# A change to a kernel

A Trainium2 kernel in Tile. Each change is traced through the code before it is run; then its result is given, and at the end why.

## The inputs

From the reference program:

~~~python
D_MODEL = 1024
BATCH = 1
SEQ = 1024
DEPTH = 1
D_MIX = 2 * D_MODEL
D_SSM = D_MIX // 2
SSM_HEAD_DIM = 64
SSM_HEADS = D_SSM // SSM_HEAD_DIM
SSM_GROUPS = 2
SSM_HEADS_PER_GROUP = SSM_HEADS // SSM_GROUPS
D_STATE = 128
D_CONV = 5
CHUNK = 128
D_XBC = D_SSM + 2 * SSM_GROUPS * D_STATE
D_ATTN = D_MIX - D_SSM
ATTN_HEADS = 8
ATTN_HEAD_DIM = D_ATTN // ATTN_HEADS // 2
ATTN_V_DIM = 2 * ATTN_HEAD_DIM
Q_BLOCK = 128
D_IN_PROJ = D_SSM + D_XBC + 2 * SSM_HEADS + 4 * D_ATTN
ALPHA = (2.0 * DEPTH) ** 0.25
BETA = (8.0 * DEPTH) ** -0.25
LN_EPS = 1e-5
RMS_EPS = 1e-5
kernel_name = "hybrid_ssd_diffattn_deepnorm_encoder"
_first_inputs = setup_inputs
_narrow_inputs = setup_inputs
~~~

The reference program's inputs, by name, type and shape:

~~~text
x: float32 [1, 1024, 1024]
ln_emb_g: float32 [1024]
ln_emb_b: float32 [1024]
w_in: float32 [1, 1024, 6688]
conv_w: float32 [1, 5, 1536]
conv_b: float32 [1, 1536]
A_log_fwd: float32 [1, 16]
A_log_bwd: float32 [1, 16]
dt_bias_fwd: float32 [1, 16]
dt_bias_bwd: float32 [1, 16]
D_skip: float32 [1, 16]
ssm_norm_g: float32 [1, 1024]
lambda_q1: float32 [1, 64]
lambda_k1: float32 [1, 64]
lambda_q2: float32 [1, 64]
lambda_k2: float32 [1, 64]
subln_g: float32 [1, 128]
w_out: float32 [1, 2048, 1024]
ln_g: float32 [1, 1024]
ln_b: float32 [1, 1024]
~~~

## The kernel

This version passes the check below. Parts that the changes do not touch are left out, as marked.

~~~python
import math
from contextlib import ExitStack
import concourse.bass as bass
import concourse.tile as tile
from concourse import mybir
from concourse.masks import make_identity
from concourse._compat import with_exitstack
F32 = mybir.dt.float32
F32R = mybir.dt.float32r
F16 = mybir.dt.float16
U32 = mybir.dt.uint32
AF = mybir.ActivationFunctionType
ALU = mybir.AluOpType
PSUM = bass.MemoryType.PSUM
DRAM = bass.MemoryType.DRAM
S = 1024
D = 1024
KB = 8
NCH = 8
NB = 52
Z0, X0, DT0 = 0, 1024, 2560
Q0, K0, V0, G0 = 2592, 3616, 4640, 5664
EPS = 1e-5
ALPHA = 2.0 ** 0.25
MARGIN = 0.8
def col_bcast(ap, n):
    return ap.unsqueeze(len(ap.shape)).broadcast_to(list(ap.shape) + [n])
def _tiles(args):
    return [a.tensor.name for a in args if hasattr(a, "tensor")]
def _width(ap):
    n = 1
    for s in ap.shape[1:]:
        n *= s
    return n
class Loom:
    def __init__(self, tc):
        self.tc = tc
        self.free = {}
        self.ready = {}
        self.used = {}
        self.by = {}
        self.busy = {}
        self.held = set()
        self.lanes = []
        self.count = 0
# ... lines 46 to 62 left out
    def slot(self, key, start, cost):
        busy = self.busy.setdefault(key, [])
        i = len(busy)
        while i and busy[i - 1][1] > start:
            i -= 1
        while i < len(busy) and busy[i][0] - start < cost:
            start = max(start, busy[i][1])
            i += 1
        busy.insert(i, (start, start + cost))
        del busy[:-300]
        return start
    def add(self, gen, rank, margin=MARGIN):
        self.lanes.append([0.0, rank, self.count, gen, None, margin])
        self.count += 1
    def run(self, until=None):
        while self.lanes and not (until and until()):
            now = self.free.get("PE", 0.0)
            best = None
            for ln in self.lanes:
                if ln[4] is not None and not ln[4]():
                    continue
                k = (max(ln[0], now), ln[1], ln[2])
                if best is None or k < best[0]:
                    best = (k, ln)
            ln = best[1]
            ln[4] = None
            try:
                w = next(ln[3])
            except StopIteration:
                self.lanes.remove(ln)
                continue
            if w is None:
                ln[0] = 0.0
            elif callable(w):
                ln[0], ln[4] = 0.0, w
            else:
                ln[0] = ln[5] + max(self.ready.get(t, 0.0) for t in _tiles(w if isinstance(w, tuple) else (w,)))
class Engine:
    def __init__(self, loom, engine, key, cost, pinned=False):
        self.loom, self.engine, self.key, self.cost, self.pinned = loom, engine, key, cost, pinned
    def __getattr__(self, op):
        f = getattr(self.engine, op)
        def call(*args, **kw):
            r = f(*args, **kw)
            if self.pinned:
                self.loom.tc.keep_in_program_order(r)
            args = list(args)
            out = kw.pop("out") if "out" in kw else args.pop(0)
            outs = [out] + ([kw.pop("accum_out")] if "accum_out" in kw else [])
            ins = [a for a in args + list(kw.values()) if hasattr(a, "shape")]
            func = next((a for a in args if isinstance(a, AF)), kw.get("op"))
            self.loom.note(self.key, self.cost(op, out, ins, func), _tiles(outs), _tiles(ins))
            return r
        return call
class Pool:
    def __init__(self, loom, pool, under=(), fifo=True):
        self.loom, self.pool, self.rings, self.fifo = loom, pool, {}, fifo
        self.base = max([0.0] + [max(loom.ready.get(t, 0.0), loom.used.get(t, 0.0))
                                 for p in under for ring in p.rings.values() for t in ring])
    def tile(self, shape, dtype, name, tag=None, bufs=1):
        t = self.pool.tile(list(shape), dtype, name=name, tag=tag or name, bufs=bufs)
        ring = self.rings.setdefault(tag or name, [])
        if len(ring) == bufs:
            last = {o: max(self.loom.ready.get(o, 0.0), self.loom.used.get(o, 0.0)) for o in ring}
            old = ring[0] if self.fifo else min(ring, key=lambda o: (o in self.loom.held, last[o]))
            ring.remove(old)
            self.loom.ready[t.name] = last[old]
        else:
            self.loom.ready[t.name] = self.base
        ring.append(t.name)
        return t
def _pe_cost(op, out, ins, func=None):
    n = _width(out)
    if op == "transpose":
        return 0.107
    if ins[0].dtype == F32R:
        return max(0.107, n * 0.000417 + 0.003)
    return max(0.214, n * 0.00167)
def _dve_cost(op, out, ins, func=None):
    n = _width(out)
    if op == "reciprocal":
        return 0.06 + n * 0.0083
    if op in ("bn_stats", "tensor_reduce"):
        return 0.06 + _width(ins[0]) * 0.00105
    fast = op in ("tensor_scalar", "tensor_copy") and ins[0].space != PSUM
    return 0.07 + n * (0.00055 if fast else 0.00105)
_table = {AF.Silu: "silu", AF.Exp: "exp", AF.Ln: "exp"}
def _act_cost(op, out, ins, func=None, state=[None]):
    cost = 0.12 + _width(out) * 0.00083
    table = _table.get(func, state[0])
    if table != state[0]:
        state[0] = table
        cost += 1.3
    return cost
def _pool_cost(op, out, ins, func=None):
    if op == "tensor_scalar":
        return 0.07 + _width(out) * 0.001
    return 0.07 + _width(out) * (0.00225 if func is not ALU.pow else 0.4)
def _dma_cost(op, out, ins, func=None):
    return 0.05 + out.shape[0] * _width(out) * 4 / 300e3
# ... lines 163 to 170 left out
):
    nc = tc.nc
    loom = Loom(tc)
    T = Engine(loom, nc.tensor, "PE", _pe_cost, pinned=True)
    V = Engine(loom, nc.vector, "DVE", _dve_cost)
    A = Engine(loom, nc.scalar, "ACT", _act_cost)
    P = Engine(loom, nc.gpsimd, "POOL", _pool_cost)
    VO = Engine(loom, nc.vector, "DVE", _dve_cost, pinned=True)
    AO = Engine(loom, nc.scalar, "ACT", _act_cost, pinned=True)
    SP = Engine(loom, nc.sync, "DMA", _dma_cost)
    x, out = x[0], out[0]
    w_in, w_out, conv_w = w_in[0], w_out[0], conv_w[0]
    def open_pool(stack, name, under=(), **kw):
        return Pool(loom, stack.enter_context(tc.tile_pool(name=name, bufs=1, **kw)), under, kw.get("space") != PSUM)
    const = open_pool(ctx, "const")
# ... lines 186 to 190 left out
    def bank(shape=(128, 512)):
        return pm.tile(shape, F32, name="bk", bufs=4)
    def dma(dst, src):
        SP.dma_start(dst, src)
    def transpose(dst, src, n=128):
        T.transpose(dst, src, ident[:n, :n])
    ident = const.tile([128, 128], F32, name="ident")
    make_identity(nc, ident)
    ones = const.tile([128, 128], F32, name="ones")
    P.memset(ones, 1.0)
    ones_r = const.tile([128, 128], F32R, name="ones_r")
    V.tensor_copy(ones_r, ones)
    mhalf = const.tile([128, 1], F32, name="mhalf")
    P.memset(mhalf, -0.5)
    dist = const.tile([128, 1920], F16, name="dist")
    cols = const.tile([128, 104], F32, name="cols")
    bro = const.tile([128, 80], F32, name="bro")
    neg_lam = const.tile([128, 1], F32, name="neg_lam")
    c_eg, c_eb, c_cw, c_cb, c_sg, c_sub = 0, 8, 16, 76, 88, 96
    a_log, dt_bias, d_skip = bro[:, 0:32], bro[:, 32:64], bro[:, 64:80]
    mv = [const.tile([128, 2], F32, name=f"mv{b}") for b in range(NCH)]
    rstd = [const.tile([128, 1], F32, name=f"rstd{b}") for b in range(NCH)]
    h_hi = [[hp.tile([128, 512], F32R, name=f"hh{h}_{k}") for k in range(KB)] for h in range(2)]
    h_lo = [[hp.tile([128, 512], F32R, name=f"hl{h}_{k}") for k in range(KB)] for h in range(2)]
    h_done = [0, 0]
    h_used = [0, 0]
    def stage_w(col, i, pool, bufs):
        st = pool.tile([128, 4, 128], F32, name="wst", bufs=bufs)
        return st, w_in[512 * i:512 * i + 512, col:col + 128].rearrange("(k p) n -> p k n", p=128)
    def places_w():
        return [wp.tile([128, 4, 128], F32R, name=n, bufs=4) for n in ("whi", "wlo")]
    def split_w(st, hi, lo, act=A):
        act.copy(hi, st)
        P.tensor_sub(lo, st, hi.bitcast(F32))
        return hi, lo
    class Block:
        def __init__(self, col, evac, when=None, after=None):
            self.col, self.evac, self.when, self.after = col, evac, when, after
            self.w, self.begun = [], 0
            self.pair = self.last = False
# ... lines 231 to 286 left out
    y_dram = [dr.tile([128, 16, 128], F32, name=f"yd{k}") for k in range(8)]
    acs_dr = [dr.tile([16, NCH, 128], F32, name=f"acs_d{d}") for d in range(2)]
    zd = [dr.tile([NCH, 128, 512], F32, name=f"zd{g}") for g in range(2)]
# ... lines 290 to 292 left out
    s_p = open_pool(sx, "s_p", space=PSUM)
    sp = open_pool(sx, "sp")
    late = {}
    def sbank(shape=(128, 512)):
        return s_p.tile(shape, F32, name="sb", bufs=4)
    sel = sp.tile([64, 32], F32, name="sel")
    V.tensor_add(sel, ident[0:64, 0:32], ident[0:64, 32:64])
    dts, acs, nacs, ef, dec, wend = [
        sp.tile([128, 2, NCH, 16], F32, name=n) for n in ("dts", "acs", "nacs", "ef", "dec", "wend")]
    an = sp.tile([128, 32], F32, name="an")
    class Group:
        def __init__(self):
            self.x_done = 0
            self.bc = {}
            self.z_done = 0
            self.fwd = 0
            self.diag = [0, 0]
            self.gate = self.started = 0
            self.prepared = False
            self.q = []
    G = [Group(), Group()]
    conv_turn = [0, 0]
    def conv_block(b, when, dst_of, after):
        hold = {}
        def evac(half, ps):
            if half == 0:
                raw = hold["raw"] = g0p.tile([128, S + 4], F32, name="raw", bufs=2)
                P.memset(raw[:, 0:2], 0.0)
                P.memset(raw[:, S + 2:S + 4], 0.0)
            A.copy(hold["raw"][:, 2 + 512 * half:514 + 512 * half], ps)
        def tap(k):
            return cols[:, c_cw + 12 * k + b:c_cw + 12 * k + b + 1]
# ... lines 325 to 340 left out
        queue.append(Block(X0 + 128 * b, evac, when, lambda: loom.add(conv(), 3)))
    def to_tokens(src, put):
        for half in range(2):
            pt = bank((128, 4, 128))
            yield (src, pt)
            for j in range(4):
                c = 4 * half + j
                transpose(pt[:, j, :], src[:, 128 * c:128 * c + 128])
            put(half, pt)
    def bc_block(g, name, when=None):
        def after(dst):
            G[g].bc[name] = dst
            return
            yield
        conv_block((8 if name == "b" else 10) + g, when,
                   lambda: sp.tile([128, S], F32, name=name + "_ch"), after)
    def x_block(g, j, when=None):
        gr = G[g]
        def dst():
            if j == 0:
                gr.xt = [(late["yl"] if g else g0p).tile([128, 4, 512], F32, name=f"xt{h}")
                         for h in range(2)]
            return g0p.tile([128, S], F32, name="xc")
        def after(xc):
            yield from to_tokens(
                xc, lambda half, pt: A.copy(gr.xt[half][:, :, 128 * j:128 * j + 128], pt))
            gr.x_done += 1
        conv_block(4 * g + j, when, dst, after)
    def z_block(g, j, when=None):
        def evac(half, ps):
            zr = late["sq"].tile([128, 512], F32, name="zr", bufs=2)
            A.copy(zr, ps)
            def tail():
                pt = bank((128, 4, 128))
                yield (zr, pt)
                for i in range(4):
                    transpose(pt[:, i, :], zr[:, 128 * i:128 * i + 128])
                zs = late["sq"].tile([128, 4, 128], F32, name="zs", tag="zr", bufs=2)
                A.activation(zs, pt, AF.Silu)
                dma(zd[g][4 * half:4 * half + 4, :, 128 * j:128 * j + 128].rearrange("c p n -> p c n"), zs)
                G[g].z_done += 1
            loom.add(tail(), 2)
        queue.append(Block(Z0 + 512 * g + 128 * j, evac, when))
    with tc.tile_pool(name="dp", bufs=1) as dp_, tc.tile_pool(name="p0", bufs=1) as p0_:
        dp, p0 = Pool(loom, dp_), Pool(loom, p0_)
        rows = p0.tile([128, 128], F32, name="rows")
        P.memset(rows, 0.0)
        P.iota(dist, pattern=[[-1, 1920]], base=896, channel_multiplier=1,
               allow_small_or_imprecise_dtypes=True)
        up = dp.tile([128, 128], F32, name="up")
        low = dp.tile([128, 128], F32, name="low")
        up_i = sp.tile([128, 128], U32, name="up_i")
        wd = dp.tile([128, KB, 32], F32, name="wd")
        wd2 = dp.tile([128, KB, 64], F32R, name="wd2")
        dtc = dp.tile([64, S], F32, name="dtc")
        sm = [dp.tile([128, 2, NCH, 16], F32, name=f"sm{i}") for i in range(4)]
        xn = {}
        def load_x(b):
            xn[b] = p0.tile([128, D], F32, name="xb", bufs=8)
            dma(xn[b], x[128 * b:128 * b + 128, :])
        nmr = [p0.tile([128, 1], F32, name=f"nmr{b}") for b in range(NCH)]
        def row_stats(b):
            st = p0.tile([128, 2, 6], F32, name="st", bufs=4)
            for j in range(2):
                VO.bn_stats(st[:, j, :], xn[b][:, 512 * j:512 * j + 512])
            VO.bn_aggr(mv[b], st)
            ve = p0.tile([128, 1], F32, name="ve", bufs=4)
            P.tensor_scalar(ve, mv[b][:, 1:2], EPS, 1.0, op0=ALU.add, op1=ALU.mult)
            P.tensor_tensor(rstd[b], ve, mhalf, op=ALU.pow)
            P.tensor_scalar(nmr[b], mv[b][:, 0:1], rstd[b], -1.0, op0=ALU.mult, op1=ALU.mult)
        def row_norm(b, eng, t=slice(0, D)):
            if eng is VO:
                VO.tensor_scalar(xn[b][:, t], xn[b][:, t], mv[b][:, 0:1], rstd[b],
                                 op0=ALU.subtract, op1=ALU.mult)
            else:
                AO.activation(xn[b][:, t], xn[b][:, t], AF.Identity, scale=rstd[b], bias=nmr[b])
        def load_rows():
            for r, src in ((c_eg, ln_emb_g), (c_eb, ln_emb_b)):
                dma(rows[r:r + 8, :], src.rearrange("(k p) -> k p", p=128))
            for r, src in ((c_cb, conv_b[0]), (c_sg, ssm_norm_g[0]), (c_sub, subln_g[0])):
                n = src.shape[0] // 128
                dma(rows[r:r + n, :], src.rearrange("(k p) -> k p", p=128))
            dma(rows[c_cw:c_cw + 60, :], conv_w.rearrange("t (k p) -> (t k) p", p=128))
        def to_channels():
            for half in range(2):
                for kk in range(0, KB, 4):
                    pts = [sbank() for _ in range(4)]
                    for js in ((0, 1, 2), (3,)):
                        for k in range(kk, kk + 4):
# ... lines 430 to 436 left out
                            t = p0.tile([128, 512], F32, name="ht", bufs=4)
# ... lines 438 to 457 left out
        def lambdas():
            lq = dp.tile([128, 4, 64], F32, name="lq")
            for i, src in enumerate((lambda_q1, lambda_k1, lambda_q2, lambda_k2)):
                dma(lq[:, i, :], src[0].partition_broadcast(128))
            lp = dp.tile([128, 2, 64], F32, name="lp")
            ls = dp.tile([128, 2], F32, name="ls2")
            V.tensor_mul(lp[:, 0, :], lq[:, 0, :], lq[:, 1, :])
            V.tensor_mul(lp[:, 1, :], lq[:, 2, :], lq[:, 3, :])
            V.tensor_reduce(ls, lp, axis=mybir.AxisListType.X, op=ALU.add)
            A.activation(ls, ls, AF.Exp)
            V.tensor_sub(ls[:, 0:1], ls[:, 0:1], ls[:, 1:2])
            V.tensor_scalar(neg_lam, ls[:, 0:1], 0.8 - 0.6, -1.0, op0=ALU.add, op1=ALU.mult)
        def steps_lane():
            for half in range(2):
                ps = bank()
                for k in range(KB):
# ... lines 474 to 476 left out
                    T.matmul(ps[0:64], wd2[:, k, :], h_hi[half][k], start=(k == 0), stop=False)
                    T.matmul(ps[0:64], wd2[:, k, :], h_lo[half][k], start=False, stop=(k == KB - 1))
                A.copy(dtc[:, 512 * half:512 * half + 512], ps[0:64])
            P.affine_select(out=up, in_=ones, pattern=[[1, 128]], compare_op=ALU.is_ge,
                            fill=0.0, base=0, channel_multiplier=-1)
            P.affine_select(out=low, in_=ones, pattern=[[-1, 128]], compare_op=ALU.is_ge,
                            fill=0.0, base=0, channel_multiplier=1)
            VO.tensor_copy(up_i, up)
            for i, src in enumerate((A_log_fwd, A_log_bwd, dt_bias_fwd, dt_bias_bwd, D_skip)):
                dma(bro[:, 16 * i:16 * i + 16], src[0].partition_broadcast(128))
            lambdas()
            pt = bank()
            yield (dtc, pt)
            for c in range(NCH):
                T.matmul(pt[:, 32 * c:32 * c + 32], dtc[:, 128 * c:128 * c + 128], sel,
                         start=True, stop=True)
            u, e, z, p = sm
            for d in range(2):
# ... lines 495 to 535 left out
            row = dp.tile([128, 2, 128], F32, name="acs_row")
            V.tensor_copy(row, pt[:, 0:256].rearrange("p (d l) -> p d l", d=2))
            for d in range(2):
                for c in range(NCH):
                    dma(acs_dr[d][:, c, :], row[16 * c:16 * c + 16, d, :])
            late["steps"] = True
        for name in ("b", "c"):
            bc_block(0, name)
        load_x(0)
        load_x(1)
        load_rows()
        load_x(2)
        load_x(3)
        dma(wd, w_in[:, DT0:DT0 + 32].rearrange("(k p) n -> p k n", p=128))
        queue[0].pair = True
        first = []
        for i in range(2):
            for b in queue[:2]:
                st, src = stage_w(b.col, i, p0, 4)
                dma(st, src)
                first.append((b, st))
        for b in range(4, 8):
            load_x(b)
        row_stats(0)
        row_stats(1)
        row_norm(0, AO)
        ptc = bank()
        transpose(ptc[:, 0:128], rows)
        row_norm(1, AO)
        row_stats(2)
        row_stats(3)
        row_norm(2, AO)
        AO.copy(cols, ptc[:, 0:104])
        row_norm(3, VO, slice(0, 512))
        row_norm(3, AO, slice(512, D))
        AO.copy(wd2[:, :, 0:32], wd)
        VO.tensor_sub(wd2[:, :, 32:64], wd, wd2[:, :, 0:32].bitcast(F32))
        for b, st in first[:2]:
            b.w.append(split_w(st, *places_w(), act=AO))
        first = first[2:]
        loom.add(to_channels(), 1)
# ... lines 577 to 582 left out
    yl = late["yl"] = open_pool(sx, "yl", (dp, p0))
    sq = late["sq"] = open_pool(sx, "sq", (dp, p0))
    def ssd(g):
        gr = G[g]
        hs = slice(8 * g, 8 * g + 8)
        cb = []
        env = {}
        def heads(t):
            return t.rearrange("p (h e) -> p h e", h=8)
        def states():
            yield lambda: gr.x_done == 4 and len(gr.bc) == 2
            xt, b_ch, c_ch = gr.xt, gr.bc["b"], gr.bc["c"]
            b_tok = yl.tile([128, NCH, 128], F32, name="b_tok")
            yt = env["yt"] = [yl.tile([128, 4, 512], F32, name=f"yt{h}") for h in range(2)]
            H = [yl.tile([128, 512], F32, name=f"H{d}") for d in range(2)]
            yield from to_tokens(b_ch, lambda half, pt: A.copy(b_tok[:, 4 * half:4 * half + 4, :], pt))
            dg = yl.tile([128, NCH], F32, name="dg")
            dc = yl.tile([128, NCH, 8], F32, name="dc")
            for half in range(2):
                pt = bank((128, 4, 128))
                yield (c_ch, pt)
                for j in range(4):
                    t = slice(128 * (4 * half + j), 128 * (4 * half + j) + 128)
                    T.matmul(pt[:, j, :], b_ch[:, t], c_ch[:, t], start=True, stop=True)
                m = yl.tile([128, 4, 128], F32, name="cb", bufs=2)
                A.copy(m, pt)
                cb.append(m)
                tm = sq.tile([128, 4, 128], F32, name="tmd", tag="tm", bufs=2)
                V.tensor_mul(tm, pt, ident.unsqueeze(1).broadcast_to([128, 4, 128]))
                V.tensor_reduce(dg[:, 4 * half:4 * half + 4], tm, axis=mybir.AxisListType.X, op=ALU.add)
            gr.prepared = True
            V.tensor_mul(dc, dts[:, 1, :, hs], col_bcast(dg, 8))
            V.tensor_add(dc, dc, d_skip[:, hs].unsqueeze(1).broadcast_to([128, NCH, 8]))
            def start_y(c, eng):
                eng.tensor_mul(heads(yt[c // 4][:, c % 4, :]), heads(xt[c // 4][:, c % 4, :]),
                               col_bcast(dc[:, c, :], 64))
                gr.started += 1
            for c in range(7, 3, -1):
                start_y(c, V if c % 2 else P)
            for d in (1, 0):
                order = range(NCH) if d == 0 else range(NCH - 1, -1, -1)
                for i, c in enumerate(order):
                    xc, yc = xt[c // 4][:, c % 4, :], yt[c // 4][:, c % 4, :]
                    if d == 1 and c < 4:
                        start_y(c, V if c % 2 else P)
                    if i < NCH - 1:
                        xw = sq.tile([128, 512], F32, name="xw", bufs=2)
                        V.tensor_mul(heads(xw), heads(xc), col_bcast(wend[:, d, c, hs], 64))
                    if i > 0:
                        po = sbank()
                        yield (H[d], po)
                        T.matmul(po, c_ch[:, 128 * c:128 * c + 128], H[d], start=True, stop=True)
                        efc = col_bcast(ef[:, d, c, hs], 64)
                        if i < NCH - 1:
                            P.tensor_mul(heads(H[d]), heads(H[d]), col_bcast(dec[:, d, c, hs], 64))
                        tm = sq.tile([128, 512], F32, name="tm", tag="tm", bufs=2)
                        V.tensor_mul(heads(tm), heads(po), efc)
                        P.tensor_add(yc, yc, tm)
                    if i < NCH - 1:
                        pss = sbank()
                        yield (xw, pss)
                        T.matmul(pss, b_tok[:, c, :], xw, start=True, stop=True)
                        if i == 0:
                            A.copy(H[d], pss)
                        else:
                            yield (H[d], pss)
                            V.tensor_add(H[d], H[d], pss)
                    gr.fwd += 1 - d
        order = [(1, h) for h in range(4)] + [(0, h) for h in range(8)] + [(1, h) for h in range(4, 8)]
        def maps():
            loaded = []
            def load():
                half, h = order[len(loaded)]
                t = [sq.tile([128, 4, 128], F32, name="t1", bufs=2),
                     sq.tile([128, 4, 128], F32, name="t2", bufs=3)]
                for d in range(2):
                    dma(t[d], acs_dr[d][8 * g + h:8 * g + h + 1, 4 * half:4 * half + 4, :]
                        .rearrange("o c l -> (o c) l").partition_broadcast(128))
                loaded.append(t)
            yield lambda: late.get("sq") is not None
            load()
            yield lambda: len(cb) == 2
            for n, (half, h) in enumerate(order):
                yield lambda: sum(gr.diag) + 2 > n
                if n + 1 < len(order):
                    load()
                cs = slice(4 * half, 4 * half + 4)
                hh = 8 * g + h
                t1, t2 = loaded[n]
                yield (t1, t2)
                for j in range(4):
                    A.activation(t1[:, j, :], t1[:, j, :], AF.Identity,
                                 bias=nacs[:, 0, 4 * half + j, hh:hh + 1])
                V.tensor_add(t2, t2, col_bcast(nacs[:, 1, cs, hh], 128))
                yield t1
                V.copy_predicated(t2, up_i.unsqueeze(1).broadcast_to([128, 4, 128]), t1)
                A.activation(t2, t2, AF.Exp)
                gr.q.append((half, h, t2))
        def diag():
            for _ in order:
                yield lambda: bool(gr.q)
                half, h, t2 = gr.q.pop(0)
                yield lambda: gr.started >= (4 if half else 8)
                yield t2
                V.tensor_mul(t2, t2, cb[half])
                py = bank((128, 4, 64))
                yield (t2, py)
                for j in range(4):
                    T.matmul(py[:, j, :], t2[:, j, :], gr.xt[half][:, j, 64 * h:64 * h + 64],
                             start=True, stop=True)
                yo = env["yt"][half][:, :, 64 * h:64 * h + 64]
                V.tensor_add(yo, yo, py)
                gr.diag[half] += 1
        def gate():
            gz = {}
            def load(c):
                gz[c] = sq.tile([128, 512], F32, name="gz", bufs=2)
                dma(gz[c], zd[g][c])
            yield lambda: gr.z_done == 8
            load(0)
            load(1)
            for c in range(NCH):
                half = c // 4
                yield lambda: gr.diag[half] == 8 and gr.fwd > c
                y = env["yt"][half][:, c % 4, :]
                ms = sq.tile([128, 1], F32, name="ms", bufs=2)
                V.tensor_mul(y, y, gz[c])
                A.activation(gz[c], y, AF.Square, accum_out=ms)
                if c + 2 < NCH:
                    load(c + 2)
                V.tensor_scalar(ms, ms, 1.0 / 512, EPS, op0=ALU.mult, op1=ALU.add)
                P.tensor_tensor(ms, ms, mhalf, op=ALU.pow)
                yield ms
                V.tensor_scalar(y, y, ms, None, op0=ALU.mult)
                pt = bank((128, 4, 128))
                yield (y, pt)
                for b in range(4):
                    transpose(pt[:, b, :], y[:, 128 * b:128 * b + 128])
                ys = sq.tile([128, 4, 128], F32, name="ys", tag="tm", bufs=2)
                V.tensor_mul(ys, pt, col_bcast(cols[:, c_sg + 4 * g:c_sg + 4 * g + 4], 128))
                dma(y_dram[c][:, 4 * g:4 * g + 4, :], ys)
                gr.gate += 1
        for rank, lane in enumerate((states, diag, maps, gate)):
            loom.add(lane(), 4 + rank / 8)
    for j in range(4):
        z_block(0, j)
    for j in range(4):
        x_block(1, j)
    bc_block(1, "b", lambda: G[0].prepared)
    bc_block(1, "c", lambda: G[0].fwd == NCH)
    for j in range(4):
        z_block(1, j)
    ssd(0)
    loom.run(lambda: G[0].gate == NCH and G[1].x_done == 4 and len(G[1].bc) == 2)
# ... lines 737 to 741 left out
    def exp_table():
        tc.keep_in_program_order(nc.scalar.preload_act_table_set("natural_log_exp_and_others"))
    class Head:
        def __init__(self, h):
            self.pool = lambda: ep if h % 2 == 0 else att["op"]
            self.q, self.k, self.v, self.g = [], 0, 0, 0
            self.scored = self.summed = self.done = 0
    heads_ = [Head(h) for h in range(8)]
    def free_since(h, what, n):
        if h == 0 and what != "done":
            return None
        if h < 2:
            return lambda: state["open"]
        return lambda: getattr(heads_[h - 2], what) == n
    def proj_q(h):
        H = heads_[h]
        sc = 0.125 * 2.0 ** (h + 1)
        def evac(half, ps):
            q = H.pool().tile([128, 2, 512], F32R, name="q", bufs=2)
            for m in range(2):
                a, b = slice(64 * m, 64 * m + 64), slice(64 - 64 * m, 128 - 64 * m)
                A.activation(q[a, m, :], ps[a], AF.Copy, scale=sc)
                V.scalar_tensor_tensor(q[b, m, :], ps[a], sc, q[a, m, :].bitcast(F32),
                                       op0=ALU.mult, op1=ALU.subtract)
            H.q.append(q)
        queue.append(Block(Q0 + 128 * h, evac, free_since(h, "scored", 8)))
    def proj_k(h):
        H = heads_[h]
        def evac(half, ps):
            if half == 0:
                H.kk = H.pool().tile([128, 2, S], F32R, name="kk")
                H.kl = H.pool().tile([128, S], F32R, name="kl")
            t = slice(512 * half, 512 * half + 512)
            for m in range(2):
                a, b = slice(64 * m, 64 * m + 64), slice(64 - 64 * m, 128 - 64 * m)
                A.copy(H.kk[a, m, t], ps[a])
                V.tensor_sub(H.kl[a, t], ps[a], H.kk[a, m, t].bitcast(F32))
                dma(H.kk[b, m, t].bitcast(F32), H.kk[a, m, t].bitcast(F32))
            H.k += 1
        queue.append(Block(K0 + 128 * h, evac, free_since(h, "scored", 8)))
    def proj_v(h):
        H = heads_[h]
        def evac(half, ps):
            if half == 0:
                H.vh = H.pool().tile([128, NCH, 128], F32R, name="vh")
                H.vl = H.pool().tile([128, NCH, 128], F32R, name="vl")
            vc = (att["ap"] if h else late["sq"]).tile([128, 512], F32, name="vc", tag="zr", bufs=2)
            A.copy(vc, ps)
            def tail():
                pt = bank((128, 4, 128))
                yield (vc, pt)
                for j in range(4):
                    transpose(pt[:, j, :], vc[:, 128 * j:128 * j + 128])
                t = slice(4 * half, 4 * half + 4)
                A.copy(H.vh[:, t, :], pt)
                V.tensor_sub(H.vl[:, t, :], pt, H.vh[:, t, :].bitcast(F32))
                H.v += 1
            loom.add(tail(), 3)
        queue.append(Block(V0 + 128 * h, evac, free_since(h, "summed", 4)))
    def proj_g(h):
        H = heads_[h]
        def evac(half, ps):
            if half == 0:
                H.gate = att["ap"].tile([128, S], F32, name="gate", bufs=2)
            A.copy(H.gate[:, 512 * half:512 * half + 512], ps)
            if half == 1:
                A.activation(H.gate, H.gate, AF.Silu)
                exp_table()
                H.g = 1
        queue.append(Block(G0 + 128 * h, evac, free_since(h, "done", 2)))
    def project_head(h):
        for f in (proj_q, proj_k, proj_v, proj_g):
            f(h)
# ... lines 815 to 822 left out
    sub8 = ap.tile([128, 1], F32, name="sub8")
# ... lines 824 to 827 left out
    def scores():
        for h, H in enumerate(heads_):
            m_h = 2.0 ** -(h + 1)
            for tb in range(8):
                yield lambda: len(H.q) > tb // 4 and H.k == 2
                yield lambda: count["s"] - count["t"] < 2
                nm = ap.tile([128, 2], F32, name="nm", bufs=2)
                ls = ap.tile([128, 2], F32, name="ls", bufs=2)
# ... lines 836 to 839 left out
                for m in range(2):
                    sc.append(a_s.tile([128, S], F32, name="sc", bufs=2))
# ... lines 842 to 848 left out
                for m in range(2):
                    p = ap.tile([128, S], F32, name=f"p{m}", bufs=2)
# ... lines 851 to 860 left out
    def combine():
        for _ in range(64):
# ... lines 863 to 865 left out
            rs = ap.tile([128, 2], F32, name="rs", bufs=2)
# ... lines 867 to 875 left out
    def values():
        for _ in range(64):
            yield lambda: bool(maps_)
            H, tb, w = maps_.pop(0)
            if tb % 2 == 0:
                wh = ap.tile([128, NCH, 256], F32R, name="wh")
                wl = ap.tile([128, NCH, 256], F32R, name="wl")
# ... lines 883 to 897 left out
            if tb % 4 == 1:
                H.o = ap.tile([128, 512], F32, name="o", bufs=2)
# ... lines 900 to 910 left out
    def finish(H, o, half):
        h = heads_.index(H)
        osq = ap.tile([128, 512], F32, name="osq")
        A.activation(osq, o, AF.Square)
        hi = ap.tile([128, 512], F32R, name="osh", tag="rt")
        lo = ap.tile([128, 512], F32R, name="osl", tag="msq")
# ... lines 917 to 920 left out
        T.matmul(pms, ones_r, hi, start=True, stop=False)
        T.matmul(pms, ones_r, lo, start=False, stop=True)
        rt = ap.tile([128, 512], F32, name="rt")
        ms = ap.tile([128, 512], F32, name="msq")
        V.tensor_scalar(ms, pms, 1.0 / 128, EPS, op0=ALU.mult, op1=ALU.add)
        A.activation(rt, ms, AF.Ln)
        A.activation(rt, rt, AF.Exp, scale=-0.5)
# ... lines 928 to 935 left out
        V.scalar_tensor_tensor(o, o, sub8, rt, op0=ALU.mult, op1=ALU.mult)
# ... lines 937 to 944 left out
    NE = 5
    last = heads_[7]
    def late_rows():
        for tag, shape, bufs, when in (
# ... lines 949 to 958 left out
            t = ap.tile([128] + list(shape), F32R, name="or", tag=tag, bufs=bufs)
            for i in range(shape[0] // 2):
                yield t[:, 2 * i, :], t[:, 2 * i + 1, :]
    def early_rows():
        for i in range(16):
            half, j = i // 8, i % 8
            yield lambda: h_used[half] > j
            yield tuple(hp.tile([128, 512], F32R, name=f"o{c}{i}", tag=f"h{c}{half}_{j}") for c in "hl")
    wo = [[] for _ in range(16)]
    def rows_out():
        yield lambda: h_used[0] > 0
        order = [(k, n) for k in range(16) for n in range(2)]
        sts = []
        def load():
            k, n = order[len(sts)]
            sts.append(ap.tile([128, 512], F32, name="ws", bufs=3))
            dma(sts[-1], w_out[128 * k:128 * k + 128, 512 * n:512 * n + 512])
# ... lines 976 to 993 left out
    def y_out():
        for tb, part in units:
# ... lines 996 to 1000 left out
            for i in range(2):
                st = wp.tile([128, 4, 128], F32, name="ys", tag="wst", bufs=2)
                dma(st, y_dram[tb][:, 8 * part + 4 * i:8 * part + 4 * i + 4, :])
                hi = wp.tile([128, 4, 128], F32R, name="oyh", tag="whi", bufs=4)
                lo = wp.tile([128, 4, 128], F32R, name="oyl", tag="wlo", bufs=4)
# ... lines 1006 to 1012 left out
    def residuals():
        yield lambda: "pool" in res
        for n, src in (("g", ln_emb_g), ("b", ln_emb_b)):
            res[n] = res["pool"].tile([128, D], F32, name=n + "_e")
# ... lines 1017 to 1019 left out
        for tb in range(8):
# ... lines 1021 to 1026 left out
            nmr = ap.tile([128, 1], F32, name="nmr", bufs=2)
            V.scalar_tensor_tensor(nmr, mv[tb][:, 0:1], -1.0, rstd[tb], op0=ALU.mult, op1=ALU.mult)
            for n, t in enumerate(halves):
                if tb < NE:
                    xr.append(res["pool"].tile([128, 512], F32, name=f"xr{tb}_{n}"))
                else:
                    tag, bufs = late[2 * (tb - NE) + n]
                    xr.append(ap.tile([128, 512], F32, name="xr", tag=tag, bufs=bufs))
# ... lines 1035 to 1039 left out
        for n, src in (("g", ln_g[0]), ("b", ln_b[0])):
            res[n + "o"] = res["pool"].tile([128, D], F32, name=n + "_o", tag=n + "_e")
            dma(res[n + "o"], src.partition_broadcast(128))
    def norm_out(tb, xr, po, final):
        st = ap.tile([128, 2, 6], F32, name="bst", bufs=2)
        om = ap.tile([128, 4], F32, name="om", bufs=2)
# ... lines 1046 to 1065 left out
    def project_out():
        acc = {}
        for tb, part in units:
            final = (tb, part) == units[-1]
            if tb not in acc:
                if tb > NE and part == 0:
                    yield lambda: last.scored == 8
                    t = a_s.tile([128, S], F32, name="sc", bufs=2)
# ... lines 1074 to 1112 left out
_INS = ["x", "ln_emb_g", "ln_emb_b", "w_in", "conv_w", "conv_b", "A_log_fwd", "A_log_bwd",
        "dt_bias_fwd", "dt_bias_bwd", "D_skip", "ssm_norm_g", "lambda_q1", "lambda_k1",
        "lambda_q2", "lambda_k2", "subln_g", "w_out", "ln_g", "ln_b"]
def kernel(**inputs):
# ... lines 1117 to 1121 left out
    for name in _INS:
        a = _np.ascontiguousarray(inputs[name])
        arrays[f"in_{name}_dram"] = a
        args.append(nc.dram_tensor(f"in_{name}_dram", a.shape, mybir.dt.from_np(a.dtype),
                                   kind="ExternalInput").ap())
    args.append(nc.dram_tensor("out_0_dram", (1, S, D), F32, kind="ExternalOutput").ap())
# ... lines 1128 to 1132 left out
~~~

## The check

Each version is built for the chip and then run in the instruction-level simulator with its race detector on. The run must end, and the outputs must be finite and agree with the reference within bounds. A version can fail by a data race, a semaphore race, a deadlock, NaN or inf, wrong values, a read of memory that it has not written, or a refusal by the build. The simulator fills memory that was never written with NaN and refuses most reads of bytes that still belong to an earlier tile. Tile gives a tile its slot at its first write; tiles of one tag take their slots in the order in which the code first writes them, while other ready work may be reordered; a deadlock over slots is found when the kernel is built.

## Change 1, to the kernel above

~~~diff
--- before.py
+++ after.py
@@ -18,6 +18,7 @@
 KB = 8
 NCH = 8
 NB = 52
+ZB = 0
 Z0, X0, DT0 = 0, 1024, 2560
 Q0, K0, V0, G0 = 2592, 3616, 4640, 5664
 EPS = 1e-5
@@ -196,18 +197,14 @@
         T.transpose(dst, src, ident[:n, :n])
     ident = const.tile([128, 128], F32, name="ident")
     make_identity(nc, ident)
-    ones = const.tile([128, 128], F32, name="ones")
-    P.memset(ones, 1.0)
     ones_r = const.tile([128, 128], F32R, name="ones_r")
-    V.tensor_copy(ones_r, ones)
     mhalf = const.tile([128, 1], F32, name="mhalf")
     P.memset(mhalf, -0.5)
     dist = const.tile([128, 1920], F16, name="dist")
     cols = const.tile([128, 104], F32, name="cols")
-    bro = const.tile([128, 80], F32, name="bro")
+    d_skip = const.tile([128, 16], F32, name="d_skip")
     neg_lam = const.tile([128, 1], F32, name="neg_lam")
     c_eg, c_eb, c_cw, c_cb, c_sg, c_sub = 0, 8, 16, 76, 88, 96
-    a_log, dt_bias, d_skip = bro[:, 0:32], bro[:, 32:64], bro[:, 64:80]
     mv = [const.tile([128, 2], F32, name=f"mv{b}") for b in range(NCH)]
     rstd = [const.tile([128, 1], F32, name=f"rstd{b}") for b in range(NCH)]
     h_hi = [[hp.tile([128, 512], F32R, name=f"hh{h}_{k}") for k in range(KB)] for h in range(2)]
@@ -295,11 +292,8 @@
     late = {}
     def sbank(shape=(128, 512)):
         return s_p.tile(shape, F32, name="sb", bufs=4)
-    sel = sp.tile([64, 32], F32, name="sel")
-    V.tensor_add(sel, ident[0:64, 0:32], ident[0:64, 32:64])
-    dts, acs, nacs, ef, dec, wend = [
-        sp.tile([128, 2, NCH, 16], F32, name=n) for n in ("dts", "acs", "nacs", "ef", "dec", "wend")]
-    an = sp.tile([128, 32], F32, name="an")
+    dts, nacs, ef, dec, wend = [
+        sp.tile([128, 2, NCH, 16], F32, name=n) for n in ("dts", "nacs", "ef", "dec", "wend")]
     class Group:
         def __init__(self):
             self.x_done = 0
@@ -387,12 +381,21 @@
         P.memset(rows, 0.0)
         P.iota(dist, pattern=[[-1, 1920]], base=896, channel_multiplier=1,
                allow_small_or_imprecise_dtypes=True)
+        ones = dp.tile([128, 128], F32, name="ones")
+        P.memset(ones, 1.0)
+        V.tensor_copy(ones_r, ones)
         up = dp.tile([128, 128], F32, name="up")
         low = dp.tile([128, 128], F32, name="low")
         up_i = sp.tile([128, 128], U32, name="up_i")
+        bro = dp.tile([128, 64], F32, name="bro")
+        a_log, dt_bias = bro[:, 0:32], bro[:, 32:64]
+        sel = dp.tile([64, 32], F32, name="sel")
+        V.tensor_add(sel, ident[0:64, 0:32], ident[0:64, 32:64])
+        an = dp.tile([128, 32], F32, name="an")
         wd = dp.tile([128, KB, 32], F32, name="wd")
         wd2 = dp.tile([128, KB, 64], F32R, name="wd2")
         dtc = dp.tile([64, S], F32, name="dtc")
+        acs = dp.tile([128, 2, NCH, 16], F32, name="acs")
         sm = [dp.tile([128, 2, NCH, 16], F32, name=f"sm{i}") for i in range(4)]
         xn = {}
         def load_x(b):
@@ -482,8 +485,9 @@
             P.affine_select(out=low, in_=ones, pattern=[[-1, 128]], compare_op=ALU.is_ge,
                             fill=0.0, base=0, channel_multiplier=1)
             VO.tensor_copy(up_i, up)
-            for i, src in enumerate((A_log_fwd, A_log_bwd, dt_bias_fwd, dt_bias_bwd, D_skip)):
+            for i, src in enumerate((A_log_fwd, A_log_bwd, dt_bias_fwd, dt_bias_bwd)):
                 dma(bro[:, 16 * i:16 * i + 16], src[0].partition_broadcast(128))
+            dma(d_skip, D_skip[0].partition_broadcast(128))
             lambdas()
             pt = bank()
             yield (dtc, pt)
@@ -592,10 +596,8 @@
         def states():
             yield lambda: gr.x_done == 4 and len(gr.bc) == 2
             xt, b_ch, c_ch = gr.xt, gr.bc["b"], gr.bc["c"]
-            b_tok = yl.tile([128, NCH, 128], F32, name="b_tok")
             yt = env["yt"] = [yl.tile([128, 4, 512], F32, name=f"yt{h}") for h in range(2)]
-            H = [yl.tile([128, 512], F32, name=f"H{d}") for d in range(2)]
-            yield from to_tokens(b_ch, lambda half, pt: A.copy(b_tok[:, 4 * half:4 * half + 4, :], pt))
+            H = yl.tile([128, 512], F32, name="H")
             dg = yl.tile([128, NCH], F32, name="dg")
             dc = yl.tile([128, NCH, 8], F32, name="dc")
             for half in range(2):
@@ -610,6 +612,29 @@
                 tm = sq.tile([128, 4, 128], F32, name="tmd", tag="tm", bufs=2)
                 V.tensor_mul(tm, pt, ident.unsqueeze(1).broadcast_to([128, 4, 128]))
                 V.tensor_reduce(dg[:, 4 * half:4 * half + 4], tm, axis=mybir.AxisListType.X, op=ALU.add)
+            b_hi = yl.tile([128, NCH, 128], F32R, name="b_hi")
+            pts = []
+            for half in range(2):
+                pt = bank((128, 4, 128))
+                loom.held.add(pt.name)
+                pts.append(pt)
+                yield (b_ch, pt)
+                for j in range(4):
+                    c = 4 * half + j
+                    transpose(pt[:, j, :], b_ch[:, 128 * c:128 * c + 128])
+                A.copy(b_hi[:, 4 * half:4 * half + 4, :], pt)
+            b_lo = sp.tile([128, NCH, 128], F32R, name="b_lo", tag="b_ch")
+            for half in range(2):
+                cs = slice(4 * half, 4 * half + 4)
+                V.tensor_sub(b_lo[:, cs, :], pts[half], b_hi[:, cs, :].bitcast(F32))
+                loom.held.remove(pts[half].name)
+            c_hi, c_lo = [yl.tile([128, S], F32R, name=n) for n in ("c_hi", "c_lo")]
+            for half in (1, 0):
+                t = slice(512 * half, 512 * half + 512)
+                A.copy(c_hi[:, t], c_ch[:, t])
+                P.tensor_sub(c_lo[:, t], c_ch[:, t], c_hi[:, t].bitcast(F32))
+            Hs = sp.tile([128, 2, 512], F32R, name="Hs", tag="c_ch")
+            Hh, Hl = Hs[:, 0, :], Hs[:, 1, :]
             gr.prepared = True
             V.tensor_mul(dc, dts[:, 1, :, hs], col_bcast(dg, 8))
             V.tensor_add(dc, dc, d_skip[:, hs].unsqueeze(1).broadcast_to([128, NCH, 8]))
@@ -626,27 +651,36 @@
                     if d == 1 and c < 4:
                         start_y(c, V if c % 2 else P)
                     if i < NCH - 1:
-                        xw = sq.tile([128, 512], F32, name="xw", bufs=2)
+                        xw = sq.tile([128, 512], F32, name="xw")
+                        xh, xl = [sq.tile([128, 512], F32R, name=n, bufs=1) for n in ("xh", "xl")]
                         V.tensor_mul(heads(xw), heads(xc), col_bcast(wend[:, d, c, hs], 64))
+                        A.copy(xh, xw)
+                        V.tensor_sub(xl, xw, xh.bitcast(F32))
                     if i > 0:
                         po = sbank()
-                        yield (H[d], po)
-                        T.matmul(po, c_ch[:, 128 * c:128 * c + 128], H[d], start=True, stop=True)
+                        t = slice(128 * c, 128 * c + 128)
+                        yield (Hs, c_lo, po)
+                        T.matmul(po, c_hi[:, t], Hh, start=True, stop=False)
+                        T.matmul(po, c_lo[:, t], Hh, start=False, stop=False)
+                        T.matmul(po, c_hi[:, t], Hl, start=False, stop=True)
                         efc = col_bcast(ef[:, d, c, hs], 64)
-                        if i < NCH - 1:
-                            P.tensor_mul(heads(H[d]), heads(H[d]), col_bcast(dec[:, d, c, hs], 64))
                         tm = sq.tile([128, 512], F32, name="tm", tag="tm", bufs=2)
                         V.tensor_mul(heads(tm), heads(po), efc)
                         P.tensor_add(yc, yc, tm)
                     if i < NCH - 1:
                         pss = sbank()
-                        yield (xw, pss)
-                        T.matmul(pss, b_tok[:, c, :], xw, start=True, stop=True)
+                        yield (xl, b_lo, pss)
+                        T.matmul(pss, b_hi[:, c, :], xh, start=True, stop=False)
+                        T.matmul(pss, b_lo[:, c, :], xh, start=False, stop=False)
+                        T.matmul(pss, b_hi[:, c, :], xl, start=False, stop=True)
                         if i == 0:
-                            A.copy(H[d], pss)
+                            A.copy(H, pss)
                         else:
-                            yield (H[d], pss)
-                            V.tensor_add(H[d], H[d], pss)
+                            V.tensor_add(H, H, pss)
+                        A.copy(Hh, H)
+                        P.tensor_sub(Hl, H, Hh.bitcast(F32))
+                        if i < NCH - 2:
+                            P.tensor_mul(heads(H), heads(H), col_bcast(dec[:, d, order[i + 1], hs], 64))
                     gr.fwd += 1 - d
         order = [(1, h) for h in range(4)] + [(0, h) for h in range(8)] + [(1, h) for h in range(4, 8)]
         def maps():
@@ -670,13 +704,20 @@
                 hh = 8 * g + h
                 t1, t2 = loaded[n]
                 yield (t1, t2)
-                for j in range(4):
-                    A.activation(t1[:, j, :], t1[:, j, :], AF.Identity,
-                                 bias=nacs[:, 0, 4 * half + j, hh:hh + 1])
-                V.tensor_add(t2, t2, col_bcast(nacs[:, 1, cs, hh], 128))
-                yield t1
-                V.copy_predicated(t2, up_i.unsqueeze(1).broadcast_to([128, 4, 128]), t1)
-                A.activation(t2, t2, AF.Exp)
+                if n % 2:
+                    for d, t in enumerate((t1, t2)):
+                        for j in range(4):
+                            A.activation(t[:, j, :], t[:, j, :], AF.Exp,
+                                         bias=nacs[:, d, 4 * half + j, hh:hh + 1])
+                    V.copy_predicated(t2, up_i.unsqueeze(1).broadcast_to([128, 4, 128]), t1)
+                else:
+                    for j in range(4):
+                        A.activation(t1[:, j, :], t1[:, j, :], AF.Identity,
+                                     bias=nacs[:, 0, 4 * half + j, hh:hh + 1])
+                    V.tensor_add(t2, t2, col_bcast(nacs[:, 1, cs, hh], 128))
+                    yield t1
+                    V.copy_predicated(t2, up_i.unsqueeze(1).broadcast_to([128, 4, 128]), t1)
+                    A.activation(t2, t2, AF.Exp)
                 gr.q.append((half, h, t2))
         def diag():
             for _ in order:
@@ -696,24 +737,27 @@
         def gate():
             gz = {}
             def load(c):
-                gz[c] = sq.tile([128, 512], F32, name="gz", bufs=2)
+                gz[c] = sq.tile([128, 512], F32, name="gz", tag=(["gz"] * 5 + ["xw", "xh", "xl"])[c])
                 dma(gz[c], zd[g][c])
             yield lambda: gr.z_done == 8
             load(0)
-            load(1)
             for c in range(NCH):
                 half = c // 4
+                if c == 4:
+                    yield lambda: gr.fwd == NCH
+                    for i in range(5, 8):
+                        load(i)
                 yield lambda: gr.diag[half] == 8 and gr.fwd > c
                 y = env["yt"][half][:, c % 4, :]
                 ms = sq.tile([128, 1], F32, name="ms", bufs=2)
                 V.tensor_mul(y, y, gz[c])
                 A.activation(gz[c], y, AF.Square, accum_out=ms)
-                if c + 2 < NCH:
-                    load(c + 2)
+                if c < 4:
+                    load(c + 1)
                 V.tensor_scalar(ms, ms, 1.0 / 512, EPS, op0=ALU.mult, op1=ALU.add)
                 P.tensor_tensor(ms, ms, mhalf, op=ALU.pow)
                 yield ms
-                V.tensor_scalar(y, y, ms, None, op0=ALU.mult)
+                A.activation(y, y, AF.Copy, scale=ms)
                 pt = bank((128, 4, 128))
                 yield (y, pt)
                 for b in range(4):
@@ -728,9 +772,11 @@
         z_block(0, j)
     for j in range(4):
         x_block(1, j)
-    bc_block(1, "b", lambda: G[0].prepared)
-    bc_block(1, "c", lambda: G[0].fwd == NCH)
-    for j in range(4):
+    for j in range(ZB):
+        z_block(1, j)
+    bc_block(1, "b", lambda: G[0].fwd == NCH)
+    bc_block(1, "c")
+    for j in range(ZB, 4):
         z_block(1, j)
     ssd(0)
     loom.run(lambda: G[0].gate == NCH and G[1].x_done == 4 and len(G[1].bc) == 2)
~~~

### Trace

1. The diff, in order.
   - `ZB = 0` is a new constant.
   - `ones` moves from `const` to `dp`. `bro` shrinks to 64 columns in `dp`, and `d_skip` becomes its own `const` tile.
   - `sel`, `an` and `acs` move from `sp` to `dp`. The `D_skip` DMA gets its own destination.
   - `states`: `b_tok` becomes `b_hi` in `yl` and `b_lo` in `sp` tag `b_ch`. `c_hi` and `c_lo` are new. The two `H` tiles become one `H`, plus `Hs` in tag `c_ch`. Two `bk` banks are held. `xw` becomes single, with `xh` and `xl` added, and the fp32 `po` and `pss` matmuls each become three F32R ones. The decay moves one trip earlier.
   - `maps`: odd `n` applies Exp before the select.
   - `gate`: `gz` is single, with tiles 5 to 7 in tags `xw`, `xh`, `xl`. The scale by `ms` moves to ACT.
   - Queue: group 1's "b" block waits for `G[0].fwd == NCH`, and "c" has no condition of its own.

2. Who writes the moved names? `ones` has `P.memset(ones, 1.0)` before `V.tensor_copy(ones_r, ones)`, and the `affine_select` calls run inside the `dp` scope. `sel` is written by `V.tensor_add` before the `T.matmul(..., sel)` in `steps_lane`. `bro[:, 0:64]` gets four DMAs of 16 columns. `d_skip` gets `dma(d_skip, D_skip[0].partition_broadcast(128))`, 16 columns into 16, ahead of the `V.tensor_add(dc, dc, d_skip...)`. The middle of `steps_lane`, which uses `acs` and `an`, is left out. No printed line after `dp` reads either name.

3. Space while `dp` is open: `const` and `sp` lose 512 + 256 + 128 + 128 + 1024 = 2048 bytes, and `dp` gains the same 2048. That phase is unchanged.

4. Space in the `yl`/`sq` phase is close, so it is added in bytes per partition.
   - `yl`: `xt` 16384, `yt` 16384, `H` 2048, `b_hi` 4096, `c_hi` 4096, `c_lo` 4096, `cb` 4096, `dg` and `dc` 288, together 51488.
   - `sq`: `zr` 4096, `tm` 4096, `xw`, `xh`, `xl` 6144, `gz` 2048, `t1` 4096, `t2` 6144, `ms` 64, together 26688.
   - `sp`: 5120 + 512 + 8192 = 13824. `hp`: 65536. `const`: 5920.
   - `wp`, if `wst` has two buffers: 20480. `g0p`: `raw` 8256, `xt` 16384, `xc` 4096, together 28736.
   - The sum is 212672. The Trainium skill gives 224 KiB less 16 KiB of descriptor scratch, about 208 KiB, so at most a few hundred bytes remain. Any further tile in the omitted `conv` lines is unseen, so the printed lines show a fit but cannot prove it.

5. Does `b_lo` overwrite `b_ch` too early? In code, the readers of `b_ch` are the CB matmuls and the eight transposes, and all precede `V.tensor_sub(b_lo...)`. The first write of `b_lo` waits for the release of `b_ch`, so the order is safe. Its last read is at trip 6 of `d == 0`. `fwd` reaches 8 at trip 7, before the next `b_ch` can be asked for.

6. Do the held banks close a cycle? The first `pt` stays in use until `b_lo` is written, which needs the transposes into the second `pt`. The ring has four banks. At the second first-write, one is held and one may belong to an open projection block. The other printed lanes that run beside `states` write a bank and consume it without a yield between. A bank remains, and PE, pinned to program order, needs no later instruction for it. `held` changes only the planner's choice of ring entry.

7. `Hs` takes tag `c_ch`. The readers of `c_ch` are the CB matmuls, `A.copy(c_hi...)` and `P.tensor_sub(c_lo...)`, all earlier in code. `po` now reads `c_hi` and `c_lo`. Group 1's "c" block has no `when`, but it is queued behind "b", whose `when` is `fwd == NCH`. The fill lines are left out. With the queue taken in order, the last `Hs` read (trip 7, `po`) precedes the new `c_ch`.

8. Recurrence, trip by trip. At `i = 0`, `H` is a copy of `pss`, `Hh` and `Hl` are split off, and then `H` is multiplied by `dec` of `order[1]`. At `i = 1`, `po` uses the undecayed `Hh` and `Hl`, then `V.tensor_add(H, H, pss)` adds to the decayed `H`. At `i = 5`, the factor is `dec` of `order[6]`. At `i = 6`, `i < NCH - 2` is false and there is no decay, and trip 7 only reads. The old code decayed at trips 1 to 6, so the same six factors apply. `Hh` is copied before the multiply in code, and the dependence on `H` keeps that order. With `d == 0`, `i == 0` writes `H` afresh.

9. The split products are hi·hi, lo·hi and hi·lo, with start on the first and stop on the last, 512 fp32 columns in one bank. Only the lo·lo term is dropped. `V.tensor_sub(b_lo, pts[half], ...)` has a single PSUM input, which the Trainium skill's PSUM page allows. The new `P.tensor_sub` calls touch SBUF only.

10. Single buffers: `xh` for trip `i+1` waits for the trip `i` `pss` matmuls, which PE issues before the `po` of `i+1`. No later instruction is needed.

11. `gate` loads: `load(0)`, then `c = 0..3` load 1..4, and `c = 4` loads 5, 6 and 7 after `fwd == NCH`. Tile 1 waits for the Square of tile 0, which precedes it. Tags `xw`, `xh`, `xl` have had their last group-0 use by then. Each index is loaded once before use, and `fwd` never depends on `gate`. The `AF.Copy` with `scale=ms` uses a per-partition pointer scale, an operand ACTIVATE takes.

12. `maps`, odd `n`: can the Exp overflow? For `t1` the exponent is `acs` at column l plus `nacs` at partition s. For a decaying state the difference of `acs` is at most 0 on the selected side and positive on the unselected side. Over a chunk of 128 steps it passes 88 when the mean decay per step exceeds about 0.69, and fp32 Exp then gives inf. In the final `t2` such values are gone: `copy_predicated` overwrites the upper part of `t2` from `t1`, and the inf part of `t1` is never copied. No multiply by zero occurs, so no NaN forms. What remains is an inf on the way, if the inputs decay that fast and the run objects to a nonfinite intermediate. The drawn ranges of `A_log` and `dt_bias` are not shown, so this stays open.

13. Weighing. Slots, order, recurrence and tags close in steps 5 to 11. Two matters stay open: the overflow in unselected halves (step 12), the more likely, and the narrow margin of space (step 4). The riskiest new access is `b_lo` over `b_ch`, closed by the slot release after the transposes. The forecast is a pass, with inf in an intermediate as the main alternative.

Verdict before the run: it passes the check (chance of passing: 63 in 100).

### Result

The version produced NaN or inf.

~~~text
NonfiniteError: dt.float32@t2_1728_set:[[512, 128], [1, 128]]_acted has 1445 nonfinite elements, 8.819580078125%
~~~

## Trying a fix

Step 12 of the trace found this fault: the odd-`n` Exp runs before the select. The message's `t2` view is one `t2[:, j, :]` slice, 128 by 128; 1445 of its 16384 elements, 8.82%, overflowed. Both biases can stay on ACT as Identity, with Exp after `V.copy_predicated`.

~~~diff
--- before.py
+++ after.py
@@ -708,7 +708,8 @@
                     for d, t in enumerate((t1, t2)):
                         for j in range(4):
-                            A.activation(t[:, j, :], t[:, j, :], AF.Exp,
+                            A.activation(t[:, j, :], t[:, j, :], AF.Identity,
                                          bias=nacs[:, d, 4 * half + j, hh:hh + 1])
                     V.copy_predicated(t2, up_i.unsqueeze(1).broadcast_to([128, 4, 128]), t1)
+                    A.activation(t2, t2, AF.Exp)
                 else:
                     for j in range(4):
~~~

Exp now sees only selected exponents, at most about 0, as in the even branch that the earlier kernel used throughout. The odd branch still needs no `V.tensor_add`. No tile or byte is added; one ACT instruction per odd map is, and that can shift the planner's order. The run stopped in the maps, so a later fault in the split recurrence, the `gz` tags or the reuse of `b_ch` and `c_ch` could still appear. A pass is likely. Chance of passing: 85 in 100.

The patched version passed the check.

The pass confirms that the overflow came from Exp on unselected differences and that the printed slots and recurrence hold in this check; it was not run on a chip. The patch cures the fault. It gives up Exp before the select at odd `n`, but keeps both biases on ACT and `V.tensor_add` out of that branch. Taking the even branch for every `n` would also do, at the cost of that split. The exponents of `at most about 0` rest on left-out lines.

## Why change 1 failed

The rule that decides the case is that this check inspects the output of a ScalarE activation itself, so an inf that a later select would discard already fails the run. It comes from the message, which names the output of one ScalarE instruction; the check's text lists "NaN or inf" without saying where. Before the change every map ran `V.copy_predicated` first and Exp after it, so Exp saw only the selected differences.

On a chip (not run) the code replaces the inf values before `V.tensor_mul(t2, t2, cb[half])`, so likely only the checker objects.

The trace in hindsight. Step 12 reached the place and the arithmetic, then left it open with "if the inputs decay that fast and the run objects to a nonfinite intermediate". Step 13 turned that into a forecast of a pass. On the second condition, the check's text asks for finite outputs and also lists "NaN or inf" as a failure without limiting it to outputs, so an inf on the way should have weighed against a pass. The remark that `copy_predicated` removes the values protects what is used later, not the write of the Exp.

For the first condition, the replaced lines were evidence: every map selected before Exp. The change gave up that order for odd `n`, with a 128-step chunk and 16 heads in each direction, and no printed line clamps the exponent.

The limit in step 12 is slightly low: 88.7 over the at most 127 steps of a difference of `acs` gives a mean of about 0.70, not 0.69, before any other term in `nacs`. The narrow margin of step 4 was no fault: the patched version adds no tile and passed.

To carry over. When a change moves an Exp ahead of the select that discards one triangle, bound the exponent on the discarded side too, because this check inspects the Exp's own output and not only what survives.
